# A change to a kernel

A Trainium2 kernel in raw Bass. Each change is traced through the code before it is run; then its result is given, and at the end why.

## The inputs

From the reference program:

~~~python
D_MODEL = 2048
BATCH = 1
SEQ = 256
DEPTH = 2
DEC_BATCH = 8
DEC_SEQ = 1
PAST_LEN = 2048
PAGE_SIZE = 128
RW_HD = 64
RW_W = D_MODEL // 4
RW_HEADS = RW_W // RW_HD
RW_LORA_W = 64
RW_LORA_A = 64
RW_LORA_V = 32
RW_LORA_G = 128
RW_P = 3 * RW_W + RW_LORA_W + RW_LORA_A + RW_LORA_G
RW_GN_EPS = 64e-5
RET_V = 128
RET_QK = 64
RET_W = 3 * D_MODEL // 8
RET_HEADS = RET_W // RET_V
RET_P = 2 * RET_HEADS * RET_QK + 2 * RET_W
ML_V = 128
ML_QK = 64
ML_W = D_MODEL - RW_W - RET_W
ML_HEADS = ML_W // ML_V
ML_P = 2 * ML_HEADS * ML_QK + 2 * ML_W + 2 * ML_HEADS
ML_GATE_CAP = 15.0
MIX_W = RW_W + RET_W + ML_W
P_TOTAL = RW_P + RET_P + ML_P
D_FF = ((8 * D_MODEL + 3 * 256 - 1) // (3 * 256)) * 256
CHUNK = 128
ROPE_BASE = 10000.0
LN_EPS = 1e-5
NORM_EPS = 1e-6
ALPHA = (2 * DEPTH) ** 0.25
BETA = (8 * DEPTH) ** -0.25
kernel_name = 'hymba_rwkv7_retnet_mlstm_step'
~~~

The reference program's inputs, by name, type and shape:

~~~text
x_prompt: float32 [1, 256, 2048]
x_sample: float32 [8, 1, 2048]
state_rw_shift: float32 [2, 8, 2048]
state_rw_wkv: float32 [2, 8, 8, 64, 64]
state_ret: float32 [2, 8, 6, 64, 128]
state_ml_c: float32 [2, 8, 6, 64, 128]
state_ml_n: float32 [2, 8, 6, 64]
state_ml_m: float32 [2, 8, 6]
ln0_g: float32 [2048]
ln0_b: float32 [2048]
w_in: float32 [2, 2048, 6412]
rw_mu: float32 [2, 1792]
rw_w0: float32 [2, 512]
rw_w2: float32 [2, 64, 512]
rw_a0: float32 [2, 512]
rw_a2: float32 [2, 64, 512]
rw_g2: float32 [2, 128, 512]
rw_kk: float32 [2, 512]
rw_ka: float32 [2, 512]
rw_rk: float32 [2, 512]
rw_lnx_g: float32 [2, 512]
rw_lnx_b: float32 [2, 512]
rw_v0: float32 [1, 512]
rw_v1: float32 [1, 2048, 32]
rw_vmu: float32 [1, 32]
rw_v2: float32 [1, 32, 512]
ml_ib: float32 [2, 6]
ml_fb: float32 [2, 6]
ml_norm: float32 [2, 768]
w_out: float32 [2, 2048, 2048]
ln1_g: float32 [2, 2048]
ln1_b: float32 [2, 2048]
w_gate: float32 [2, 2048, 5632]
w_up: float32 [2, 2048, 5632]
w_down: float32 [2, 5632, 2048]
ln2_g: float32 [2, 2048]
ln2_b: float32 [2, 2048]
~~~

## The kernel

This version passes the check below. Parts that the changes do not touch are left out, as marked.

~~~python
import numpy as np
import concourse.bass as bass
from concourse import mybir
F32 = mybir.dt.float32
F32R = mybir.dt.float32r
ALU = mybir.AluOpType
ACT = mybir.ActivationFunctionType
AX = mybir.AxisListType
D = 2048
SEQ, NS = 256, 8
T = SEQ + NS
TW = T + NS
TX = TW + 2
XW = -(-TX // 16) * 16
DEPTH = 2
KB = D // 128
# ... lines 17 to 31 left out
GC = 512
RING = 4
# ... lines 34 to 41 left out
TAIL = 12
# ... lines 43 to 51 left out
def constants():
    f = np.float32
    p, q = np.arange(128)[:, None], np.arange(128)[None, :]
    ident = (p == q)
# ... lines 56 to 63 left out
    masks = np.concatenate([strict, incl, neg] + [diagonal(m) for m in [first] + levels], 1).astype(f)
# ... lines 65 to 79 left out
    sel = np.zeros((32 + RW_HEADS, AH + 4, 128), f)
# ... lines 81 to 86 left out
    sums = np.concatenate([np.zeros((128, AH - 1)), np.ones((128, 1)), np.zeros((128, 127 + RW_HEADS - 2)),
                           head[:, None] == np.arange(2)[None], np.zeros((128, 126))], 1).astype(f)
    same = np.zeros((128, NS), f)
# ... lines 90 to 92 left out
    return {'c_mod8': mod8, 'c_base': base, 'c_ident2': ident2, 'c_masks': masks, 'c_rot': rot, 'c_ret': ret, 'c_gam': gam,
            'c_sel': sel.reshape(32 + RW_HEADS, -1), 'c_sums': sums}
def build(nc, a, o):
    mm, tr = nc.tensor.matmul, nc.tensor.transpose
    ds = bass.ds
    here = [-(-nc.sbuf_base // 32) * 32]
    def put(name, shape, dt=F32):
        n = int(np.prod(shape[1:])) * 4
        t = nc.alloc_sbuf_tensor_at(name, shape, dt, offset=here[0])
        here[0] += -(-n // 32) * 32
        return t
    x_at = here[0]
    xh = put("x_hi", [128, KB, XW], F32R)
    xl = put("x_lo", [128, KB, XW], F32R)
    raw = put("w_raw", [128, RING, 2, GC])
    wh = put("w_hi", [128, RING, 2, GC], F32R)
    wl = put("w_lo", [128, RING, 2, GC], F32R)
# ... lines 110 to 114 left out
    masks = put("masks", [128, 3 * 128 + 7 * 64])
    strict_incl, incl, neg = masks[:, 0:256], masks[:, 128:256], masks[:, 256:384]
    dmask = lambda i: masks[:, 384 + 64 * i:448 + 64 * i]
# ... lines 118 to 126 left out
    ident, halves, ones = (base[:, i, :] for i in range(3))
    arena = -(-here[0] // 64) * 64
    def at(name, off, shape, dt=F32):
        assert arena + off + int(np.prod(shape[1:])) * 4 <= nc.sbuf_usable_end, name
        return nc.alloc_sbuf_tensor_at(name, shape, dt, offset=arena + off)
    BLK, BLW = T * 4, TW * 4
# ... lines 133 to 154 left out
    F_R = 2 * FB * HW * 4
    F_SG = F_R + KB * BLK
    F_GU = F_SG + 4 * BLK
# ... lines 158 to 161 left out
    sg = at("sig_gate", F_SG, [128, 4, T])
# ... lines 163 to 171 left out
    P_LN = small[0]
    assert F_END + 1024 <= P_LN
    ln_s = little("ln_sum", [128, T])
    ln_m = little("ln_stat", [128, T])
    parts = at("row_parts", P_LN + T * 4, [128, T], F32R)
    prm_rows = [at("params_rows_first", F_SG, [PRM_ROWS, 128]), at("params_rows_next", F_R, [PRM_ROWS, 128])]
    prm0_tok = at("params0_rows", F_SG + 512, [32, 128])
# ... lines 179 to 211 left out
    shift_toks = [at("shift_rows_first", P_RET, [NS, D]), at("shift_rows_next", F_R + 512, [NS, D])]
    shift_out = at("shift_out", O_H + 2 * BLK, [1 + NS, D])
# ... lines 214 to 252 left out
    over_x = lambda name, off, shape: nc.alloc_sbuf_tensor_at(name, shape, F32, offset=x_at + off)
    X_L = KB * XW * 4
    gains = over_x("y_gains", 0, [128, 2, D])
    gains_s = at("y_gains_sample", F_END, [128, 2, 128])
    Y = over_x("y_tokens", X_L, [128, 2, D])
    ysm = over_x("y_sample_rows", X_L + 8 * D, [128, 128])
    ysq_s = over_x("y_sample_squares", X_L + 8 * D + 512, [128, 128])
    gcol = over_x("y_gain_columns", 8 * D, [128, 2, 128])
    mod8 = at("same_sample", P_LN, [128, 128])
    rsm = at("y_sample_columns", P_LN + 512, [128, 128])
    ycol = at("y_columns", P_LN + T * 4, [128, 46, 2])
# ... lines 264 to 272 stand in the diff
    xsq = at("x_sample_squares", 8 * D + 512, [128, 128])
    xcol = at("x_columns", 8 * D + 1024, [128, 64])
    st6 = xcol[:, 0:48].rearrange("p (t k) -> p t k", t=2)
    mv = xcol[:, 48:52].rearrange("p (t k) -> p t k", t=2)
    sd = xcol[:, 52:54]
    xm1, xnm, xm2, xsd = (xcol[:, 54 + i:55 + i] for i in range(4))
    sel_raw = at("selectors_loaded", P_RW, [128, AH + 4, 128])
    ps = nc.alloc_psum_tensor("psum", [128, 8, 512], F32)
# ... lines 281 to 286 left out
    S = Names()
# ... lines 288 to 316 left out
    def over(ap, n):
        return ap.unsqueeze(2).to_broadcast([ap.shape[0], ap.shape[1], n])
    def each(ap, m):
        return ap.unsqueeze(1).to_broadcast([ap.shape[0], m, ap.shape[1]])
# ... lines 321 to 326 left out
    def each2(ap, m):
        return ap.unsqueeze(1).unsqueeze(1).to_broadcast([ap.shape[0], m, 2, ap.shape[1]])
# ... lines 329 to 348 left out
        before = l * sum(width(p) - 1 for p in range(OPEN, IN_GROUPS + 4)) + sum(width(p) - 1 for p in range(OPEN, pos))
# ... lines 350 to 383 left out
    class Parts:
# ... lines 385 to 397 left out
        def to(self, name):
# ... lines 399 to 401 left out
            following = self.names.index(name) + 1
# ... lines 403 to 405 left out
    with block:
        @block.sync
        def _(sp):
# ... lines 409 to 412 left out
            def load(s, j, src, k0, c0):
                free(s)
                sp.dma_start(raw[:, j % RING, :, :], src[:, k0:k0 + 2, ds(c0, GC)]).then_inc(raw_loaded[j % RING], 16)
# ... lines 416 to 418 left out
            for l in range(DEPTH):
# ... lines 420 to 427 left out
                for i in range(8 * IN_GROUPS):
                    s, group, k = slab0(l, 'in') + i, IN_ORDER[i // 8], 2 * (i % 8)
                    if group == TAIL:
                        free(s)
                        rj, c0 = raw[:, s % RING], TAIL * GC
                        sp.dma_start(rj[:, :, 0:262], win[:, k:k + 2, c0:c0 + 262]).then_inc(raw_loaded[s % RING], 16)
                        sp.dma_start(rj[:, :, 288:294], win[:, k:k + 2, c0 + 262:c0 + 268]).then_inc(tail_loaded[s % RING], 16)
                        if l:
                            sp.dma_start(rj[:, :, 320:352], v1[:, k:k + 2, :]).then_inc(tail_loaded[s % RING], 16)
                    else:
                        load(s, s, win, k, GC * group)
# ... lines 439 to 482 left out
                for part in ((2, 3, 4, 0, 1), (5, 6, 7)):
                    for g in range(4):
                        for j in part:
                            load(s, s, wo, 2 * j, g * GC)
# ... lines 487 to 519 left out
                with sp.Fori(1, FF_GROUPS) as it:
                    for j in range(16):
                        load(it * 16 + (slab0(l, 'up') + j), j, wg if j < 8 else wu, 2 * (j % 8), it * GC)
                wd = a['w_down'][l].rearrange("(k p) n -> p k n", p=128)
                if l + 1 < DEPTH:
                    with sp.Fori(0, 2) as it:
                        for j in range(2 * DOWN_SLABS):
                            load(it * (2 * DOWN_SLABS) + (slab0(l, 'down') + j), j, wd, 2 * (j % DOWN_SLABS),
                                 it * (2 * GC) + GC * (j // DOWN_SLABS))
                else:
                    for j in range(4 * DOWN_SLABS):
                        load(slab0(l, 'down') + j, j, wd, 2 * (j % DOWN_SLABS), GC * (j // DOWN_SLABS))
                        if j == 28:
                            sp.wait_ge(S.x_taken, 3)
                            sp.dma_start(mod8[:, :], a['c_mod8']).then_inc(S.start_loaded, 16)
# ... lines 535 to 541 stand in the diff
                    sp.dma_start(o['y_sample'][:, 0, :].rearrange("s (b c) -> b s c", c=128), ysm[:, :]).then_inc(S.y_stored, 16)
                t, c = i // 4, GC * (i % 4)
                sp.wait_ge(S.ln_folded, 2 * DEPTH + i + (2 if i == 7 else 1))
                sp.dma_start(o['y_prompt'][0, 128 * t:128 * t + 128, c:c + GC], Y[:, t, c:c + GC]).then_inc(S.y_stored, 16)
            sp.wait_ge(S.y_stored, 16 * 9)
            sp.wait_ge(S.shift_stored, 32 * DEPTH)
            sp.wait_ge(S.rw_stored, 16 * 4 * DEPTH)
            sp.wait_ge(S.state_stored, 16 * 5 * DEPTH)
            sp.wait_ge(S.ml_stored, 16 * 10 * DEPTH)
        @block.tensor
        def _(pe):
# ... lines 553 to 634 left out
            def to_rows(src, n, w, bank0, sem):
                for b in range(n):
                    last = tr(ps[0:w, bank0 + b // 4, 128 * (b % 4):128 * (b % 4) + 128], src(b), ident)
                last.then_inc(sem, 1)
            def turn_layer(l, bank, c0):
                pe.wait_ge(S.prm_loaded, 16 * (13 * (l + 1) + l))
                pr = PRM_ROWS if l else PRM_ROWS - 4
                tr(ps[:, bank, c0:c0 + pr], prm_rows[l][0:pr, :], ident[0:pr, 0:pr])
                pe.wait_ge(S.shift_loaded, 16 * (l + 1))
                for b in range(KB):
                    last = tr(ps[:, bank + 1, c0 + 8 * b:c0 + 8 * b + 8], shift_toks[l][:, 128 * b:128 * b + 128],
                              ident[0:NS, 0:NS])
# ... lines 647 to 660 left out
            def turn_rows(blk, bank0, n):
                for b in range(n):
                    bank = ps[:, bank0 + b // 2, 256 * (b % 2):256 * (b % 2) + 256]
                    for t in range(2):
                        last = tr(bank[:, 128 * t:128 * t + 128], x_tok[:, t, 128 * (blk + b):128 * (blk + b) + 128], ident)
# ... lines 666 to 668 left out
            tr(ps[:, 0, 0:32], prm0_tok[:, :], ident[0:32, 0:32]).then_inc(S.prm0_turned, 1)
# ... lines 670 to 677 left out
            tr(ps[:, 1, 128:256], xs[:, :], ident).then_inc(S.x_turned, 1)
# ... lines 679 to 681 left out
            def attention(l, ml, n, bg):
# ... lines 683 to 686 left out
                for c in range(NCH):
# ... lines 688 to 692 left out
                    else:
                        pe.wait_ge(S.a_prepared, n + 1)
                        pe.wait_ge(S.bank_free, freed(l, IN_GROUPS - 1 if ml else IN_ORDER.index(6)))
                    for p in range(AP_):
                        tr(ps[:, 4, 128 * p:128 * p + 128], kw[:, p, CH * c:CH * c + CH], ident)
                    for h in range(AH):
                        last = tr(ps[:, 5 + h // 4, 128 * (h % 4):128 * (h % 4) + 128],
                                  vT(h)[:, CH * c:CH * c + CH], ident)
# ... lines 701 to 793 left out
            for l in range(DEPTH):
# ... lines 795 to 1001 left out
                for c in range(NCH):
                    tr(ps[:, 7, 8 * c:8 * c + AH], row(0)[:, CH * c:CH * c + CH], ident[0:AH, 0:AH])
# ... lines 1004 to 1017 left out
                tr(ps[0:AP_ * NS + AP_, 7, 0:128], mnf[:, :], ident).then_inc(S.state_turned, 1)
# ... lines 1019 to 1046 left out
            def turn(blk, bank0, n=4):
                for b in range(n):
                    for t in range(2):
                        last = tr(ps[:, bank0 + t, 128 * b:128 * b + 128], R[:, blk + b, 128 * t:128 * t + 128], ident)
                return last
            for j in range(YB):
# ... lines 1053 to 1055 left out
                if j in (30, 50, 74):
                    pe.wait_ge(S.evacuated, g0 + g)
                    last = turn(4 * (g - 1), 4 * ((g - 1) % 2))
                    if g == 3:
                        for i, name in enumerate(('ln2_g', 'ln2_b')):
                            last = tr(ps[:, 2, 128 * i:128 * i + 128], gcol[:, i, :], ident)
                    last.then_inc(S.y_turned, 1)
                if j in (2 * DOWN_SLABS, 3 * DOWN_SLABS):
                    pe.wait_ge(S.y_rows, g - 1)
                product(s + j, j, g0 + g, 2 * (j % DOWN_SLABS), FB - 1, hh, hl, T, setat=4 * (g % 2))
            pe.wait_ge(S.y_rows, 3)
            for n in range(4):
# ... lines 1068 to 1076 left out
                        mm(out, w0, hl[:, k, 0:T], start=False, stop=False)
                        last = mm(out, w0, hh[:, k, 0:T], start=False, stop=(k == FB - 1))
                last.then_inc(S.slab_used, 1)
                if n:
                    pe.wait_ge(S.ln_scaled, 10 * DEPTH + n)
                    if n == 3:
                        pe.wait_ge(S.y_rows, 4)
                    turn(11 + n, 2 * ((n - 1) % 2), 1).then_inc(S.y_turned, 1)
# ... lines 1085 to 1099 stand in the diff
            shifted(1)
            pe.wait_ge(S.ln_scaled, 10 * DEPTH + 5)
            tr(ps[:, 0, 128:256], rsm[:, :], ident).then_inc(S.y_turned, 1)
            shifted(2)
            shifted(3)
            for i, x in enumerate((sm1, sm2)):
                pe.wait_ge(S.ln_sum, 2 * DEPTH + 2 + i)
                mm(ps[:, 1, 128 + i:129 + i], mod8[:, :], x, start=True, stop=True).then_inc(S.ln_sum_all, 1)
# ... lines 1108 to 1110 left out
        def _(act):
            own = Own(act, S.act_steps)
            A = nc.scalar.activation
            def hi4(s0):
                for j in range(RING):
# ... lines 1116 to 1118 left out
                    A(wh[:, j, :, :], raw[:, j, :, :], ACT.Copy).then_inc(S.hi_ready, 1)
# ... lines 1120 to 1122 left out
            def hi1(s, turn=None):
# ... lines 1124 to 1127 left out
                A(wh[:, s % RING, :, :], raw[:, s % RING, :, :], ACT.Copy).then_inc(S.hi_ready, 1)
            def hi_in(l, i):
                turn = i // 4 - 2 * IN_ORDER.index(TAIL) if i < 8 * IN_GROUPS and IN_ORDER[i // 8] == TAIL else None
# ... lines 1131 to 1133 left out
            def behind(l, pos, plan_):
                def one(i):
                    at_, group = pos + i // 8, IN_ORDER[pos + i // 8]
                    for n in range(width(at_) if i % 8 == 7 else 0):
# ... lines 1138 to 1141 left out
                        if group < 3:
                            A(px[:, 4 * group + n, :], ps[:, n, 0:TW], ACT.Copy).then_inc(S.bank_free, 1)
                        elif group < 8:
                            A(pret[:, 4 * group - 14 + n, :], ps[:, n, 0:T], ACT.Copy).then_inc(S.bank_free, 1)
                        elif group == TAIL:
                            A(ptail[:, n, :], ps[:, n, 0:TW], ACT.Copy).then_inc(S.bank_free, 1)
                        else:
                            if group == 8 and n == 0:
                                act.wait_ge(S.a_done, 3 * l + 1)
                            A(pml[:, 4 * (group - 8) + n, :], ps[:, n, 0:T], ACT.Copy).then_inc(S.bank_free, 1)
# ... lines 1152 to 1154 left out
            act.dma_start(x_tok[:, 0:2, 0:D // 2], xp[:, :, 0:D // 2]).then_inc(S.x_loaded, 16)
            act.dma_start(x_tok[:, 0:2, D // 2:D], xp[:, :, D // 2:D]).then_inc(S.start_loaded, 16)
# ... lines 1157 to 1164 left out
            def early(n, s, gam_, bet_, ffn=None):
                def squares(q):
                    act.wait_ge(S.ln_centered, 4 * n + q + 1)
                    A(SQ[:, 4 * q:4 * q + 4, :], quarter(n, q), ACT.Square).then_inc(S.ln_squared, 1)
                def normal(i):
# ... lines 1170 to 1176 left out
                    A(xh[:, b0:b1, 0:T], Rp, ACT.Copy).then_inc(S.x_hi_ready, 1)
# ... lines 1178 to 1187 left out
                A(ln_m[:, :], ps[:, 5, 0:T], ACT.Sqrt, bias=eps[:, 0:1], scale=1.0 / D).then_inc(S.ln_std, 1)
# ... lines 1189 to 1207 left out
            def attention(l, ml, n, bg):
                for c in range(NCH):
                    bg.to(f'turn{c}')
                    act.wait_ge(S.a_turned, 2 * n + c + 1)
                    A(ktok[:, c, :], ps[:, 4, 0:384], ACT.Copy)
                    A(vtok[:, c, 0:512], ps[:, 5, :], ACT.Copy)
                    A(vtok[:, c, 512:768], ps[:, 6, 0:256], ACT.Copy).then_inc(S.a_tok, 1)
# ... lines 1215 to 1229 left out
                A(kst[:, :, :].rearrange("p a k -> p (a k)"), ps[:, 4, 0:128 * AP_], ACT.Copy).then_inc(S.a_kv_ready, 1)
# ... lines 1231 to 1258 left out
                if not ml:
                    act.wait_ge(S.bank_free, freed(l, IN_ORDER.index(7)))
                    A(rtmp[:, :, :], pret[:, 12:18, 0:T], ACT.Sigmoid).then_inc(S.a_gate, 1)
                if ml:
                    act.wait_ge(S.a_normed, n + 1)
                    A(oh[:, 10:14, :], ay[:, 0:4, :], ACT.Copy).then_inc(S.a_out_hi, 1)
                    bg.step()
                    act.wait_ge(S.a_out, n + 1)
                    A(oh[:, 14:16, :], ay[:, 4:6, :], ACT.Copy).then_inc(S.a_out_hi, 1)
                    bg.to('spread1')
                else:
# ... lines 1270 to 1272 left out
                    A(oh[:, 4:10, :], ay[:, :, :], ACT.Copy).then_inc(S.a_out_hi, 1)
# ... lines 1274 to 1279 left out
            act.dma_start(masks[:, :], a['c_masks']).then_inc(S.tables_loaded, 16)
# ... lines 1281 to 1284 left out
            def first_high(j):
                act.wait_ge(raw_loaded[j], 16)
                A(wh[:, j, :, :], raw[:, j, :, :], ACT.Copy).then_inc(S.hi_ready, 1)
# ... lines 1288 to 1294 left out
            def high_in(i):
                b0, b1 = PIECES[i]
                A(xh[:, b0:b1, 0:T], piece(0, i), ACT.Copy).then_inc(S.x_hi_ready, 1)
# ... lines 1298 to 1301 left out
            A(xsd, ps[:, 1, 1:2], ACT.Sqrt, bias=eps[:, 0:1], scale=1.0 / D).then_inc(S.ln_squared, 1)
            act.wait_ge(S.ln_centered, 1)
# ... lines 1304 to 1323 left out
            for l in range(DEPTH):
# ... lines 1325 to 1333 left out
                A(shift_out[:, :].rearrange("p (a b) -> p a b", a=4), ps[0:1 + NS, 4:8, :], ACT.Copy).then_inc(S.state_rows, 1)
# ... lines 1335 to 1349 left out
                A(gate[:, :, :], ps[:, 4:8, 0:T], ACT.Copy).then_inc(S.rw_g_taken, 1)
# ... lines 1351 to 1375 left out
                for c in range(NCH):
# ... lines 1377 to 1379 left out
                    A(tok[:, :, :], ps[:, 4:7, :], ACT.Copy).then_inc(S.rw_tok, 1)
                    for name in ('pairs', 'more', 'l'):
                        bg.to(f'{name}{c}')
                    if n == 0:
                        act.wait_ge(S.rw_v_mixed, 1)
                        A(vfirst[:, :, :], px[:, 8:12, 0:T], ACT.Copy).then_inc(S.rw_v_first, 1)
                    act.wait_ge(S.rw_l, n + 1)
                    for g, r in enumerate((upper, lower)):
                        last = A(pairs(lm[r, :, :]), halves_of(4, CH, RW_HEADS)[r, :, :, 64 * g:64 * g + 64], ACT.Copy)
                    last.then_inc(S.rw_l_kept, 1)
                    A(pairs(lmx[lower, :, :]), halves_of(4, CH, RW_HEADS)[lower, :, :, 0:64], ACT.Copy).then_inc(S.rw_l_kept, 1)
                    for lev in range(6):
                        bg.to(f'x{c}.{lev}')
                        for q in range(2):
# ... lines 1394 to 1397 left out
                            last = A(xm[r, hs, 0:w], ps[r, 4 + q, 0:4 * w].rearrange("p (h i) -> p h i", i=w), ACT.Copy)
                            if lev:
                                last = A(tm[r, hs, :], ps[r, 6 + q, 0:256].rearrange("p (h i) -> p h i", i=64), ACT.Copy)
# ... lines 1401 to 1404 left out
                    A(pairs(wsb[:, :].rearrange("p (h v) -> p h v", v=64)), halves_of(6, 64, RW_HEADS), ACT.Copy).then_inc(S.rw_w_kept, 1)
                    bg.to(f'u{c}')
                    act.wait_ge(S.rw_u, n + 1)
                    A(usb[:, :], ps[:, 4, :], ACT.Copy, scale=-1.0).then_inc(S.rw_u_kept, 1)
# ... lines 1409 to 1430 left out
                A(oh[:, 0:4, :], yt[:, :, :], ACT.Copy).then_inc(S.rw_out_hi, 1)
                def out_one(i):
                    q = i // 5
                    for n in range(4 if i % 5 == 4 else 0):
# ... lines 1435 to 1438 left out
                        A(R1[q][:, n, :], ps[:, n, 0:T], ACT.Copy).then_inc(S.bank_free, 1)
# ... lines 1440 to 1452 left out
                A(nrow[:, :], ps[0:AP_ * NS + AP_, 7, 0:128], ACT.Copy).then_inc(S.state_rows, 1)
# ... lines 1454 to 1474 left out
                else:
                    s = slab0(l, 'down')
                    for g, (j, m) in enumerate(((4, 28), (32, 20), (52, 24), (76, 12))):
# ... lines 1478 to 1482 left out
                        for t in range(2):
                            last = A(Y[:, t, GC * g:GC * g + GC], ps[:, 4 * (g % 2) + t, :], ACT.Copy)
                        if g == 2:
                            last = A(gains_s[:, :, :].rearrange("p a f -> p (a f)"), ps[:, 2, 0:256], ACT.Copy)
                        last.then_inc(S.y_rows, 1)
                    own(A(yroot, eps[:, 0:2], ACT.Sqrt))
            def last_rows(n):
                c = 3 * GC + 128 * n
                for t in range(2):
                    last = A(Y[:, t, c:c + 128], ps[:, 2 * (n % 2) + t, 0:128], ACT.Copy)
                last.then_inc(S.y_rows, 1)
            for n in range(3):
                act.wait_ge(S.y_turned, 4 + n)
                last_rows(n)
            act.wait_ge(S.ln_sum, 2 * DEPTH + 1)
# ... lines 1498 to 1504 stand in the diff
            own(A(nms, ps[:, 1, 128:129], ACT.Copy, scale=-1.0 / D))
            A(ysq_s[:, :], ysm[:, :], ACT.Square, bias=nms).then_inc(S.ln_squared, 1)
            act.wait_ge(S.ln_sum_all, 2 * DEPTH + 2)
            A(sds, ps[:, 1, 129:130], ACT.Sqrt, bias=eps[:, 0:1], scale=1.0 / D).then_inc(S.ln_std, 1)
        @block.vector
        def _(dve):
            v = nc.vector
            own = Own(dve, S.dve_steps)
            TT, TS, STT = v.tensor_tensor, v.tensor_scalar, v.scalar_tensor_tensor
# ... lines 1514 to 1520 left out
            def lo4(s0, slots=range(RING)):
                for j in slots:
                    dve.wait_ge(S.hi_ready, s0 + (j + 1))
                    TT(wl[:, j, :, :], raw[:, j, :, :], wh[:, j, :, :].bitcast(F32), ALU.subtract).then_inc(S.lo_ready, 1)
            def lo1(s):
                dve.wait_ge(S.hi_ready, s + 1)
                TT(wl[:, s % RING, :, :], raw[:, s % RING, :, :], wh[:, s % RING, :, :].bitcast(F32),
                   ALU.subtract).then_inc(S.lo_ready, 1)
            def out_part(l, i):
                s0, g0 = slab0(l, 'out'), group0(l, 'out')
                if i > 5 and i % 5 == 1 and i < OUT_A + 2:
                    q = (i - 6) // 5
                    dve.wait_ge(S.bank_free, freed(l, OUT_POS + q))
                    for x in (xh, xl):
                        own(STT(R1[q][:, :, :], x[:, 4 * q:4 * q + 4, 0:T].bitcast(F32), ALPHA, R1[q][:, :, :], ALU.mult, ALU.add))
# ... lines 1536 to 1548 left out
            def columns(src, at_):
                src = src.rearrange("p (c k) -> p k c", c=2)
                own(v.tensor_copy(xh[:, :, at_:at_ + 2], src))
                own(TT(xl[:, :, at_:at_ + 2], src, xh[:, :, at_:at_ + 2].bitcast(F32), ALU.subtract))
            def plain_low(n, q, gam_):
                dve.wait_ge(S.x_hi_ready, hi_ready0(n) + q + 1)
                for b in range(4):
                    last = STT(xl[:, 4 * q + b, 0:T], quarter(n, q)[:, b, :], gam_(4 * q + b), xh[:, 4 * q + b, 0:T].bitcast(F32),
                               ALU.mult, ALU.subtract)
                last.then_inc(S.x_ready, 1)
            def unmix(s, b0, g, z, more=None):
# ... lines 1560 to 1564 left out
                for b in range(4):
                    last = STT(z[:, b, :], ln_s[:, :], gwb[:, b, 0:1], ps[:, b0 + b, 0:T], ALU.mult, ALU.subtract)
                last.then_inc(S.evacuated, 1)
                dve.wait_ge(S.evacuated, g)
            def early(n, s, gam_, first, second, third):
# ... lines 1570 to 1573 left out
                own(TS(ln_s[:, :], ps[:, 4, 0:T], 1.0 / D, None, ALU.mult))
                for q in range(4):
                    Rq = quarter(n, q)
                    TT(Rq, Rq, each(ln_s[:, :], 4), ALU.subtract).then_inc(S.ln_centered, 1)
# ... lines 1578 to 1587 left out
                dve.wait_ge(S.ln_centered, 4 * n + 4)
# ... lines 1589 to 1591 left out
                def low(i):
                    b0, b1 = PIECES[i]
                    dve.wait_ge(S.x_hi_ready, hi_ready0(n) + 4 + i + 1)
                    TT(xl[:, b0:b1, 0:T], piece(n, i), xh[:, b0:b1, 0:T].bitcast(F32), ALU.subtract).then_inc(S.x_ready, 1)
# ... lines 1596 to 1619 left out
            def mix(l, b0, n, i):
                p, d = px[:, b0:b0 + n, :], diff[:, 0:n, :]
                if i == 0:
                    own(TT(d[:, :, 1:SEQ], p[:, :, 0:SEQ - 1], p[:, :, 1:SEQ], ALU.subtract))
                if i == 1:
                    own(TS(d[:, :, 0:1], p[:, :, 0:1], -1.0, None, ALU.mult))
                if i == 2:
                    own(TT(d[:, :, SEQ:T], p[:, :, T:TW], p[:, :, SEQ:T], ALU.subtract))
# ... lines 1628 to 1631 left out
            def behind_ret(l):
                r0 = 8 * IN_ORDER.index(0) - 8 * OPEN + 9
                def one(i):
# ... lines 1635 to 1638 left out
                    if i == r0:
                        dve.wait_ge(S.bank_free, freed(l, IN_ORDER.index(0)))
# ... lines 1641 to 1644 left out
            def residual_x(blk):
                Rb = R[:, blk:blk + 4, :]
                own(TS(Rb, xh[:, blk:blk + 4, 0:T].bitcast(F32), ALPHA, None, ALU.mult))
                own(STT(Rb, xl[:, blk:blk + 4, 0:T].bitcast(F32), ALPHA, Rb, ALU.mult, ALU.add))
# ... lines 1649 to 1654 left out
            def take_layer(l, bank, c0):
                dve.wait_ge(S.layer_turned, l + 1)
                npr = PRM_ROWS if l else PRM_ROWS - 4
                own(v.tensor_copy(prm2[:, l % 2, 0:npr], ps[:, bank, c0:c0 + npr]))
                sh = ps[:, bank + 1, c0:c0 + 128].rearrange("p (b s) -> p b s", s=NS)
                own(v.tensor_copy(xh[:, :, T:TW], sh))
                TT(xl[:, :, T:TW], sh, xh[:, :, T:TW].bitcast(F32), ALU.subtract).then_inc(S.layer_taken, 1)
# ... lines 1662 to 1668 left out
            def invert(n, sem):
# ... lines 1670 to 1672 left out
                TT(parts[32:32 + n, :], x, hi.bitcast(F32), ALU.subtract).then_inc(sem, 1)
            def attention(l, ml, n, bg):
# ... lines 1675 to 1692 left out
                of_head = pair(0, 2).unsqueeze(1).unsqueeze(3).to_broadcast([128, AP_, 2, NS])
                own(TT(ksp[:, :, :].rearrange("p a (e b) -> p a e b", b=NS), of_head,
                       k.unsqueeze(2).to_broadcast([128, AP_, 2, NS]), ALU.mult))
# ... lines 1696 to 1701 left out
                TT(vs[:, :, 2, :].rearrange("p a (e b) -> p a e b", b=NS), vsp,
                   vs[:, :, 0, :].bitcast(F32).rearrange("p a (e b) -> p a e b", b=NS), ALU.subtract).then_inc(S.a_kv_sample, 1)
# ... lines 1704 to 1731 left out
                for p in range(AP_):
# ... lines 1733 to 1738 left out
                    else:
                        STT(sam[:, p, :, :], sam[:, p, :, :], gam[:, p:p + 1], kv, ALU.mult, ALU.add).then_inc(S.a_pair_done, 1)
# ... lines 1741 to 1757 left out
                if ml:
# ... lines 1759 to 1768 left out
                    TS(mdn[:, :], mdn[:, :], 1e-36, None, ALU.max).then_inc(S.m_var, 1)
# ... lines 1770 to 1778 left out
                if ml:
                    TT(ay[:, 4:6, :], ay[:, 4:6, :], ps[:, 4:6, 0:T], ALU.mult).then_inc(S.a_out, 1)
                    bg.step()
                    for i, hs in enumerate((slice(0, 4), slice(4, 6))):
                        dve.wait_ge(S.a_out_hi, 3 * l + 2 + i)
                        TT(ol[:, 10 + hs.start:10 + hs.stop, :], ay[:, hs, :], oh[:, 10 + hs.start:10 + hs.stop, :].bitcast(F32),
                           ALU.subtract).then_inc(S.a_done, 1)
                    bg.to('spread1')
                else:
# ... lines 1788 to 1793 left out
                    TT(ol[:, 4:10, :], ay[:, :, :], oh[:, 4:10, :].bitcast(F32), ALU.subtract).then_inc(S.a_done, 1)
# ... lines 1795 to 1804 left out
            def low_in(i):
                b0, b1 = PIECES[i]
                dve.wait_ge(S.x_hi_ready, i + 1)
                TT(xl[:, b0:b1, 0:T], piece(0, i), xh[:, b0:b1, 0:T].bitcast(F32), ALU.subtract).then_inc(S.x_ready, 1)
# ... lines 1809 to 1820 left out
            last.then_inc(S.ln_centered, 1)
# ... lines 1822 to 1824 left out
            dve.sem_inc(S.ln_centered, 3)
# ... lines 1826 to 1829 left out
            TS(xs[:, :], xs[:, :], xnm, xsd, ALU.add, ALU.mult).then_inc(S.ln_scaled, 1)
# ... lines 1831 to 1850 left out
            for l in range(DEPTH):
# ... lines 1852 to 1909 left out
                dve.wait_ge(S.bank_free, freed(l, IN_ORDER.index(1)))
# ... lines 1911 to 1922 left out
                TS(namid[:, :, :], mid, DECAY, None, ALU.mult).then_inc(S.rw_cum, 1)
# ... lines 1924 to 1926 left out
                TS(ln_s[0:RW_HEADS, :], ps[0:RW_HEADS, 4, 0:T], 1e-24, None, ALU.max).then_inc(S.rw_kk_ss, 1)
# ... lines 1928 to 1938 left out
                if l:
                    dve.wait_ge(S.bank_free, freed(l, IN_ORDER.index(2)))
# ... lines 1941 to 1947 left out
                    dve.wait_ge(S.bank_free, freed(l, IN_ORDER.index(TAIL)))
# ... lines 1949 to 1951 left out
                    STT(ptail[r, 2, 0:T], diff[r, 0, :], vmu[r, :], ptail[r, 2, 0:T], ALU.mult, ALU.add).then_inc(S.rw_v_in, 1)
# ... lines 1953 to 1967 left out
                if l == 0:
                    dve.wait_ge(S.bank_free, freed(l, IN_ORDER.index(2)))
# ... lines 1970 to 1982 left out
                for c in range(NCH):
# ... lines 1984 to 2004 left out
                    STT(tm[:, :, :], tm[:, :, :], -1.0, each(ident2[:, :], RW_HEADS), ALU.mult, ALU.add).then_inc(S.rw_t_first, 1)
                    for lev in range(6):
# ... lines 2007 to 2017 left out
                        for q in range(2):
# ... lines 2019 to 2021 left out
                            if lev == 5:
                                yx = ps[upper, 6 + q, 0:256].rearrange("p (h i) -> p h i", i=64)
                                TS(ym[upper, hs, 64:128], yx, -1.0, None, ALU.mult).then_inc(S.rw_inverted, 1)
                            else:
                                yx = ps[:, 6 + q, 0:128].rearrange("p (h b i) -> p h b i", h=4, i=2 << lev)
                                y = ym[:, hs, 0:64].rearrange("p h (b t i) -> p h b t i", t=2, i=2 << lev)[:, :, :, 1, :]
                                TT(y, y, yx, ALU.subtract).then_inc(S.rw_masked, 1)
                    for name in ('w', 'u', 'out'):
# ... lines 2030 to 2033 left out
                        if c and name == 'w':
                            dve.wait_ge(S.bank_free, freed(l, IN_ORDER.index(TAIL)))
                            dve.wait_ge(S.mlb_loaded, 32 * (l + 1))
                            own(TS(mlb2[:, :], mlb[:, :], 1.0 / CAP, None, ALU.mult))
# ... lines 2038 to 2054 left out
                then(TT(srw[:, :, :, :], srw[:, :, :, :], wsam[:, :, :].unsqueeze(3).to_broadcast([128, 4, NS, 64]), ALU.mult))
# ... lines 2056 to 2060 left out
                own(TT(srw[:, :, :, :], srw[:, :, :, :], s1t[:, :, :, :], ALU.subtract))
# ... lines 2062 to 2072 left out
                STT(row(0), row(0), CAP, row(2), ALU.mult, ALU.subtract).then_inc(S.m_rows_c, 1)
# ... lines 2074 to 2085 left out
                for c in range(NCH):
                    cs = slice(CH * c, CH * c + CH)
                    then(v.tensor_tensor_scan(row(3)[:, cs], row(0)[:, cs], row(0)[:, cs], mcol[:, :] if c else 0.0, ALU.max, ALU.max))
                    if c + 1 < NCH:
                        then(TT(mcol[:, :], row(2)[:, CH * c + CH - 1:CH * c + CH], row(3)[:, CH * c + CH - 1:CH * c + CH], ALU.add))
                        then(v.tensor_copy(row(4)[:, CH * c + CH:CH * c + 2 * CH], mcol[:, :].to_broadcast([AH, CH])))
                TT(row(3)[:, SEQ:T], row(0)[:, SEQ:T], row(4)[:, SEQ:T], ALU.max).then_inc(S.m_rows_m, 1)
                own(TS(mparts[:, :, :], masks[:, 0:3 * T].rearrange("p (a t) -> p a t", t=T), 0.0, None, ALU.mult))
                bg.to('gn')
                dve.wait_ge(S.rw_gn_sum, 2 * l + 1)
                STT(yt[:, :, :], ps[:, 4:8, 0:T], -1.0 / RW_HD, yt[:, :, :], ALU.mult, ALU.add).then_inc(S.rw_gn_c, 1)
                dve.wait_ge(S.m_rows_m, l + 1)
                then(v.tensor_copy(mparts[0:AH, 0, :], row(3)))
                then(TT(mparts[32:32 + AH, 0, :], row(3), mparts[0:AH, 0, :].bitcast(F32), ALU.subtract))
# ... lines 2100 to 2102 left out
                for c in range(NCH):
                    cs = slice(CH * c, CH * c + CH)
                    then(TS(row(1)[:, cs], row(0)[:, cs], row(3)[:, CH * c + CH - 1:CH * c + CH], None, ALU.subtract))
                then(TT(row(1)[:, SEQ:T], row(0)[:, SEQ:T], row(3)[:, SEQ:T], ALU.subtract))
                TT(row(4), row(4), row(3), ALU.subtract).then_inc(S.m_rows_x, 1)
# ... lines 2108 to 2113 left out
                for b in range(4):
                    last = STT(yt[:, b, :], yt[:, b, :], col(l, 'rw_lnx_g', b), bonus[:, b, :], ALU.mult, ALU.add)
# ... lines 2116 to 2119 left out
                TT(ol[:, 0:4, :], yt[:, :, :], oh[:, 0:4, :].bitcast(F32), ALU.subtract).then_inc(S.rw_done, 1)
# ... lines 2121 to 2123 left out
                own(TS(pml[:, AP_:2 * AP_, 0:T], pml[:, AP_:2 * AP_, 0:T], 0.125, None, ALU.mult))
                dve.wait_ge(S.m_rows_e, l + 1)
                TT(mparts[32:32 + AH, 1, :], row(4), mparts[0:AH, 1, :].bitcast(F32), ALU.subtract)
                TT(mparts[32:32 + AH, 2, :], row(1), mparts[0:AH, 2, :].bitcast(F32), ALU.subtract).then_inc(S.m_rows_x, 1)
# ... lines 2128 to 2130 left out
                negm = neg.unsqueeze(1).unsqueeze(1).to_broadcast([128, AH, NCH, CH])
                TT(ssb[:, :, :, :].rearrange("p c h i -> p h c i"), negm,
                   ps[:, 4:7, :].rearrange("p a (e c i) -> p (a e) c i", c=NCH, i=CH), ALU.subtract).then_inc(S.m_exp_in, 1)
# ... lines 2134 to 2158 left out
                def gate_b():
                    dve.wait_ge(S.gate_sig, l * FF_GROUPS + 1)
                    for b in range(4):
                        last = STT(gu[:, b, :], gu[:, b, :], gwb[:, b, 1:2], sg[:, b, :], ALU.subtract, ALU.mult)
                    own(last)
                def up_a():
                    unmix(s1 + 16, 4, g1 + 2, sg)
                    own(TT(sg[:, :, :], sg[:, :, :], each(ln_m[:, :], 4), ALU.mult))
                    for b in range(4):
                        last = STT(gu[:, b, :], sg[:, b, :], gwb[:, b, 1:2], gu[:, b, :], ALU.subtract, ALU.mult)
# ... lines 2169 to 2172 left out
                    TT(hl[:, 0:4, 0:T], gu[:, :, :], hh[:, 0:4, 0:T].bitcast(F32), ALU.subtract).then_inc(S.hidden_ready, 1)
                early(2 * l + 1, s1, lambda b: col(l, 'ln1_g', b), gate_a, gate_b, up_a)
                dve.wait_ge(S.ml_stored, 160 * (l + 1))
                def hidden(it, turn=False):
# ... lines 2177 to 2192 left out
                    TT(hl[:, ds(it * 4, 4), 0:T], gu[:, :, :], hh[:, ds(it * 4, 4), 0:T].bitcast(F32), ALU.subtract).then_inc(S.hidden_ready, 1)
# ... lines 2194 to 2219 left out
                    columns(cols(l, 'ln2_g', 2 * KB), TW)
                    own(v.memset(gu[:, :, :], 0.0))
                    down(slab0(l, 'down'), 0, g, True)
                    down(slab0(l, 'down') + 2 * DOWN_SLABS, 8, g + 2, True)
            s, g0 = slab0(DEPTH - 1, 'down'), group0(DEPTH - 1, 'down')
            l = DEPTH - 1
            def gained(c0, c1):
# ... lines 2227 to 2233 stand in the diff
                    lo4(s + 44, range(3))
# ... lines 2235 to 2240 stand in the diff
                    own(last)
                if k in (20, 40, 64):
                    i = (20, 40, 64).index(k)
                    Rb = R[:, 4 * i:4 * i + 4, :]
# ... lines 2245 to 2254 stand in the diff
                    own(ins)
                    gained(GC * q, GC * q + GC)
            for n in range(4):
                dve.wait_ge(S.slab_used, s + YB + n + 1)
                Rb = R[:, 12 + n, :]
                TT(Rb, Rb, ps[:, 4 + n, 0:T], ALU.add).then_inc(S.ln_scaled, 1)
                if n == 2:
                    dve.wait_ge(S.y_rows, 5)
                    for t in range(2):
                        ins = v.bn_stats(yst[:, t, 18:24], Y[:, t, 3 * GC:3 * GC + 256])
                    own(ins)
                    gained(3 * GC, 3 * GC + 256)
            dve.wait_ge(S.y_rows, 6)
            for t in range(2):
                v.bn_stats(yst[:, t, 24:30], Y[:, t, 3 * GC + 256:3 * GC + 384])
            dve.wait_ge(S.y_turned, 7)
            for t in range(2):
                ins = v.bn_stats(yst[:, t, 30:36], ps[:, 2 + t, 0:128])
            own(ins)
            for t in range(2):
                last = v.bn_aggr(ymv[:, t, :], yst[:, t, :])
            last.then_inc(S.ln_sum, 1)
            dve.wait_ge(S.ln_scaled, 10 * DEPTH + 4)
# ... lines 2278 to 2284 stand in the diff
                t, c = i // 4, GC * (i % 4)
                dve.wait_ge(S.y_turned, (9, 10, 12, 13, 14, 15, 16, 17)[i])
                STT(Y[:, t, c:c + GC], Y[:, t, c:c + GC], ysd[:, t:t + 1], ps[:, 4 + i % 4, :], ALU.mult, ALU.add).then_inc(S.ln_folded, 1)
                if i == 1:
                    dve.wait_ge(S.y_rows, 9)
                    v.tensor_reduce(sm1, ysm[:, :], AX.X, ALU.add).then_inc(S.ln_sum, 1)
                if i == 3:
                    dve.wait_ge(S.ln_squared, 8 * DEPTH + 1)
                    v.tensor_reduce(sm2, ysq_s[:, :], AX.X, ALU.add).then_inc(S.ln_sum, 1)
                if i == 6:
                    dve.wait_ge(S.ln_std, 2 * DEPTH + 2)
                    own(v.reciprocal(sds, sds))
                    own(STT(ysm[:, :], ysm[:, :], nms, gains_s[:, 0, :], ALU.add, ALU.mult))
                    STT(ysm[:, :], ysm[:, :], sds, gains_s[:, 1, :], ALU.mult, ALU.add).then_inc(S.ln_folded, 1)
# ... lines 2299 to 2302 left out
_OUTS = [('y_prompt', (1, SEQ, D)), ('y_sample', (NS, 1, D)),
         ('p_shift', (DEPTH, 1, D)), ('p_wkv', (DEPTH, 1, RW_HEADS, RW_HD, RW_HD)), ('p_ret', (DEPTH, 1, AH, 64, AV)),
         ('p_mlc', (DEPTH, 1, AH, 64, AV)), ('p_mln', (DEPTH, 1, AH, 64)), ('p_mlm', (DEPTH, 1, AH)),
         ('s_shift', (DEPTH, NS, D)), ('s_wkv', (DEPTH, NS, RW_HEADS, RW_HD, RW_HD)), ('s_ret', (DEPTH, NS, AH, 64, AV)),
# ... lines 2307 to 2322 left out
~~~

## The check

Each version is built for the chip and then run in the instruction-level simulator with its race detector on. The run must end, and the outputs must be finite and agree with the reference within bounds. A version can fail by a data race, a semaphore race, a deadlock, NaN or inf, wrong values, a read of memory that it has not written, or a refusal by the build. The simulator fills memory that was never written with NaN and refuses most reads of bytes that still belong to an earlier tile. The race detector takes semaphore waits and drains, with what follows from them, as order. Queue order serves between TensorE's matmuls and transposes, except in the row-tile case below; on another engine it does not order a compute instruction's write after an earlier compute instruction's read, whatever the distance. It also counts as data races, when nothing orders them, two engines on one PSUM bank and 32-partition quadrant, reads included; two matmuls from different row tiles of one tiling mode into one bank and quadrant; and two Pool instructions in which different Q7 cores both read or both write the same 16 partitions, the cores being counted from each operand's start partition. A wait on an engine's compute instruction covers its earlier compute instructions. Most reads of SBUF or PSUM bytes last written under another tensor's name are refused, padding included.

## Change 1, to the kernel above

~~~diff
--- before.py
+++ after.py
@@ -264,9 +264,13 @@
     yst = ycol[:, 0:36, :].rearrange("p a b -> p (a b)").rearrange("p (t k) -> p t k", t=2)
     ymv, ysd, yroot = ycol[:, 36:38, :], ycol[:, 38, :], ycol[:, 39, :]
     sm1, nms, sm2, sds = (ycol[:, 40 + i, 0:1] for i in range(4))
-    ymr = ycol[:, 44:46, :]
-    yrow = over_x("y_mean_rows", 8 * D + 1024, [2, 256])
-    gain_rows = at("y_gain_rows", F_SG, [2, D])
+    nmr = ycol[:, 44, :]
+    ymr = at("y_mean_columns", P_LN + T * 4 + 384, [128, 2, 35], F32R)
+    nhi = at("y_mean_rounded", P_LN + T * 4 + 704, [128, 2], F32R)
+    yrow = nc.alloc_sbuf_tensor_at("y_mean_rows", [35, 256], F32R, offset=x_at + 8 * D + 1024)
+    gain_raw = at("y_gain_rows", F_SG, [35, D])
+    gain_rows = at("y_gain_parts", F_SG, [35, D], F32R)
+    gain_hi = nc.alloc_sbuf_tensor_at("y_gain_rounded", [35, GC], F32R, offset=x_at + X_L + 12 * GC)
     YB = 4 * DOWN_SLABS - 4
     x_tok = at("x_rows", 0, [128, 2, D])
     xs = at("x_sample_rows", 8 * D, [128, 128])
@@ -535,7 +539,8 @@
                             for i, name in enumerate(('ln2_g', 'ln2_b')):
                                 row_ = a[name][l].rearrange("(o d) -> o d", o=1).to_broadcast([128, D])
                                 sp.dma_start(gains[:, i, :], row_).then_inc(S.start_loaded, 16)
-                                sp.dma_start(gain_rows[i:i + 1, :], a[name][l].rearrange("(o d) -> o d", o=1)).then_inc(S.start_loaded, 16)
+                                for r in ((0, 2, 32, 34), (1, 33))[i]:
+                                    sp.dma_start(gain_raw[r:r + 1, :], a[name][l].rearrange("(o d) -> o d", o=1)).then_inc(S.start_loaded, 16)
             for i in range(8):
                 if i == 7:
                     sp.wait_ge(S.ln_folded, 2 * DEPTH + 8)
@@ -1085,15 +1090,15 @@
             pe.wait_ge(S.ln_scaled, 10 * DEPTH + 4)
             pe.wait_ge(S.y_rows, 5)
             turn(15, 2, 1).then_inc(S.y_turned, 1)
-            pe.wait_ge(S.start_loaded, 128)
+            pe.wait_ge(S.start_loaded, 192)
             def shifted(i):
                 if i >= 4:
                     pe.wait_ge(S.ln_folded, 2 * DEPTH + i - 3)
-                mm(ps[:, 4 + i % 4, :], yrow[0:2, 128 * (i // 4):128 * (i // 4) + 128], gain_rows[0:2, GC * (i % 4):GC * (i % 4) + GC],
+                mm(ps[:, 4 + i % 4, :], yrow[:, 128 * (i // 4):128 * (i // 4) + 128], gain_rows[:, GC * (i % 4):GC * (i % 4) + GC],
                    start=True, stop=True).then_inc(S.y_turned, 1)
             pe.wait_ge(S.ln_centered, 8 * DEPTH + 1)
             for t in range(2):
-                last = tr(ps[0:2, 1, 256 + 128 * t:384 + 128 * t], ymr[:, t, :], ident)
+                last = tr(ps[0:35, 1, 256 + 128 * t:384 + 128 * t], ymr[:, t, :].bitcast(F32), ident)
             last.then_inc(S.y_turned, 1)
             pe.wait_ge(S.y_rows, 8)
             shifted(0)
@@ -1498,7 +1503,7 @@
             A(ysd, ymv[:, :, 1], ACT.Sqrt, bias=eps[:, 0:1]).then_inc(S.ln_std, 1)
             last_rows(3)
             act.wait_ge(S.y_turned, 8)
-            A(yrow[0:2, :], ps[0:2, 1, 256:512], ACT.Copy).then_inc(S.y_rows, 1)
+            A(yrow[:, :], ps[0:35, 1, 256:512], ACT.Copy).then_inc(S.y_rows, 1)
             act.wait_ge(S.y_turned, 11)
             A(ysm[:, :], ps[:, 0, 128:256], ACT.Copy).then_inc(S.y_rows, 1)
             act.wait_ge(S.ln_sum_all, 2 * DEPTH + 1)
@@ -2227,7 +2232,14 @@
                 for t in range(2):
                     last = TT(Y[:, t, c0:c1], Y[:, t, c0:c1], gains[:, 0, c0:c1], ALU.mult)
                 own(last)
-            own(v.memset(ymr[:, :, 1], 1.0))
+            over2 = lambda x: x.unsqueeze(2).to_broadcast([128, 2, 2])
+            def gain_parts(c0):
+                own(v.tensor_copy(gain_hi[32:35, :], gain_raw[32:35, c0:c0 + GC]))
+                v.tensor_copy(gain_rows[0:3, c0:c0 + GC], gain_raw[0:3, c0:c0 + GC])
+                own(TT(gain_rows[32:35, c0:c0 + GC], gain_raw[32:35, c0:c0 + GC], gain_hi[32:35, :].bitcast(F32), ALU.subtract))
+            zeros = masks[:, 0:70].rearrange("p (t k) -> p t k", t=2)
+            own(TS(ymr[:, :, :], zeros, 0.0, None, ALU.mult))
+            own(TS(ymr[:, :, 1:34:32], zeros[:, :, 0:2], 0.0, 1.0, ALU.mult, ALU.add))
             for k in range(4, 4 * DOWN_SLABS, 4):
                 lo4(s + k, (3,) if k == 44 else range(RING))
                 if k == 40:
@@ -2235,6 +2247,8 @@
                 if k <= 16:
                     residual_x(k - 4)
                 if k == 16:
+                    for c0 in range(0, D, GC):
+                        own(TS(gain_rows[:, c0:c0 + GC], masks[0:35, 0:GC], 0.0, None, ALU.mult))
                     dve.sem_inc(S.x_taken, 1)
                     for i, name in enumerate(('ln2_g', 'ln2_b')):
                         last = v.tensor_copy(gcol[:, i, :].rearrange("p (b s) -> p b s", s=NS), over(cols(l, name, KB), NS))
@@ -2245,10 +2259,12 @@
                     dve.wait_ge(S.slab_used, s + DOWN_SLABS * (i + 1))
                     TT(Rb, Rb, ps[:, 4 * (i % 2):4 * (i % 2) + 4, 0:T], ALU.add).then_inc(S.evacuated, 1)
                     dve.wait_ge(S.evacuated, g0 + i + 1)
+                if k in (52, 56, 60, 72):
+                    gain_parts(GC * (52, 56, 60, 72).index(k))
                 if k in (48, 68, 80):
                     q = (48, 68, 80).index(k)
                     if q == 0:
-                        dve.wait_ge(S.start_loaded, 128)
+                        dve.wait_ge(S.start_loaded, 192)
                     dve.wait_ge(S.y_rows, q + 1)
                     for t in range(2):
                         ins = v.bn_stats(yst[:, t, 6 * q:6 * q + 6], Y[:, t, GC * q:GC * q + GC])
@@ -2278,7 +2294,10 @@
             v.tensor_copy(rsm[:, :].rearrange("p (b s) -> p b s", s=NS), R[:, :, SEQ:T]).then_inc(S.ln_scaled, 1)
             dve.wait_ge(S.ln_std, 2 * DEPTH + 1)
             own(v.reciprocal(ysd, ysd))
-            STT(ymr[:, :, 0], ymv[:, :, 0], -1.0, ysd, ALU.mult, ALU.mult).then_inc(S.ln_centered, 1)
+            own(STT(nmr, ymv[:, :, 0], -1.0, ysd, ALU.mult, ALU.mult))
+            own(v.tensor_copy(nhi[:, :], nmr))
+            v.tensor_copy(ymr[:, :, 0:33:32], over2(nhi[:, :].bitcast(F32)))
+            TT(ymr[:, :, 2:35:32], over2(nmr), over2(nhi[:, :].bitcast(F32)), ALU.subtract).then_inc(S.ln_centered, 1)
             dve.wait_ge(S.y_rows, 7)
             gained(3 * GC + 256, 4 * GC)
             for i in range(8):
~~~

### Trace

**Step 1. The hunks.**
- Hunk 1: `nmr` takes `ycol[:, 44, :]`. New F32R tensors are `ymr` [128, 2, 35], `nhi`, `yrow` [35, 256], `gain_rows` and `gain_hi`. `gain_raw` (F32) shares `F_SG` with `gain_rows`.
- Hunk 2: six row DMAs into `gain_raw` replace two, on `S.start_loaded`.
- Hunk 3: the PE wait goes from 128 to 192, `shifted` contracts over 35 rows in F32R, and the transposes write `ps[0:35, 1, 256:512]`.
- Hunk 4: ACT copies 35 partitions of bank 1 into `yrow`.
- Hunk 5: `gain_parts` is defined, and `ymr` is zeroed with ones in columns 1 and 33.
- Hunk 6: `gain_rows` is zeroed at `k == 16`, before `S.x_taken`.
- Hunk 7: `gain_parts` runs at k = 52, 56, 60, 72, and the DVE wait becomes 192.
- Hunk 8: `nmr` is split into high and low parts in `ymr`; `S.ln_centered` moves to the last TT.

**Step 2. Does 192 match the DMA count?** The old block issued `mod8` plus 2 × 2 DMAs, which is 80, so 128 implies 48 from earlier. The new block issues 1 + 2 + 4 + 2 = 9 DMAs, which is 144, and 48 + 144 = 192. The Trainium skill, "DMA: Bandwidth & Descriptors", warns that a partial count on a shared semaphore proves nothing. Both printed waits use the full count. Any other waiter would stand in left-out lines.

**Step 3. Addresses.** T = 264, TX = 274, XW = 288, so `X_L` = 16 × 288 × 4 = 18432.
- `yrow` spans 17408 to 18432, after `gcol` (16384 to 17408) and ending where `Y` starts.
- `ycol` takes 368 bytes from `P_LN + 1056`. `ymr` takes 384 to 664 and `nhi` 704 to 712. All lie inside the 1056 bytes of `parts` and are disjoint.
- The gain tensors keep 8192 bytes per partition at `F_SG`; `R` ends at `F_SG` if it starts at `F_R`, as `F_SG = F_R + KB * BLK` suggests.
- `gain_hi` spans `X_L` + 6144 to 8192, which is `Y[:, 0, 1536:2048]`.

No space is added.

**Step 4. Does `gain_hi` collide with `Y`?** The DVE writes and reads `gain_hi[32:35]` last at k = 72, ending in `own(TT(...))`. ACT's `g` loop lists four entries, but PE raises `S.y_turned` three times in its loop. `last_rows(0)` waits for 4, and the DVE waits `S.y_rows` 5 for columns 1536 to 1792. So three increments precede `last_rows`, and columns 1536 onward are first written there. `last_rows(0)` follows `turn(12, ...)`, which waits `S.ln_scaled` 21, a DVE increment issued after the k loop. That wait covers the last read of `gain_hi`. Columns 1536 to 2048 of `Y` are then all rewritten under `Y`'s name before `bn_stats` or `gained` reads them. The earlier tenant `xl` was last read by `residual_x(12)` at k = 16 under `own`.

**Step 5. Two names on `F_SG`: is any byte read under the wrong one?**
- k = 16: partitions 0 to 34, all 2048 columns, are written as `gain_rows`.
- The DMAs write rows 0, 1, 2, 32, 33, 34 as `gain_raw`.
- k = 52: columns 0:512 of those rows are read as `gain_raw` and rewritten as `gain_rows`. k = 56, 60 and 72 do 512, 1024 and 1536, and no chunk is visited twice.
- `shifted` reads rows 0 to 34 as `gain_rows`: six rewritten rows and 29 zero rows.

Each read meets its own name.

**Step 6. Are zeroing, DMAs and reads ordered?** The four zeroing TS are each under `own`, then `dve.sem_inc(S.x_taken, 1)` follows. SP waits `S.x_taken` 3 before the DMAs. The body of `Own` and the other increments are left out; the printed use is that `own` precedes dependent reads, and this increment is what releases `xh` to the `gains` DMA. The DVE waits 192 at k = 48, before the first `gain_parts` at 52. Inside `gain_parts`, the bare `tensor_copy` touches partitions 0:3 and the TT touches 32:35. The TT's `own` covers both before the next call rewrites `gain_hi`. PE reads only after `S.ln_centered` 17.

**Step 7. Does zeroing overwrite `sg` or `gu` under a live reader?** The range covers `sg` (4224 bytes) and the start of `F_GU`. The last printed reader is the DVE's `TT(hl..., gu, hh...)`. The owned `residual_x` instructions come between it and the zeroing, and a wait on them covers it. That TT reads `hh`, so it follows the producer of `hh`; those waits are left out. The same cover applies to the zeroing of `ymr` only through earlier waits such as those behind `lo4`, also left out. It writes inside the 1056 bytes of `parts` in which `ycol` already lives, beside `ycol` and not on it.

**Step 8. Can `masks × 0` give NaN?** `masks[0:35, 0:512]` includes `neg` in columns 256:384, whose definition is left out. The printed line `TS(mparts, masks[:, 0:3 * T], 0.0, ...)` multiplies the same columns on all partitions by zero, and only rows 0:AH and 32:32+AH of `mparts` are rewritten. An infinite `neg` would leave NaN in the rows between. `neg` is therefore taken as finite. `zeros` uses columns 0:70 of `strict`.

**Step 9. Values.** `0:33:32` gives columns 0 and 32 (n_hi), `1:34:32` gives 1 and 33 (1.0), and `2:35:32` gives 2 and 34 (n_lo). Gain rows 0, 1, 2 hold g_hi, b_hi, g_hi, and rows 32, 33, 34 hold g_lo, b_lo, g_lo. The sum is (n_hi + n_lo)(g_hi + g_lo) + b_hi + b_lo, the old n·g + b. Rows 3 to 31 are zero on both sides.

**Step 10. Hunk 8's neighbours.** `nmr` and `nhi` are owned before use. The copy and the TT write different columns of `ymr` and only read `nhi`. The increment on the TT covers the copy, and the count stays 17.

**Step 11. Bank 1 now reaches quadrant 1.** Its previous reader is `last_rows(2)`, which raises `S.y_rows` to 6. The DVE waits for 6 before raising `S.ln_centered` 17, which PE awaits. ACT reads after `S.y_turned` 8. The later `mod8` matmuls into bank 1 follow `pe.wait_ge(S.y_rows, 8)`. `last_rows(3)` reads banks 2 and 3. All `shifted` matmuls start at partition 0, one row tile.

**Step 12. Legality.** Both SBUF inputs of the `gain_parts` TT start at partition 32, as the Trainium skill, "VectorE: DVE Perf Modes", requires. The DMAs are F32 to F32, with no cast on SP. Both matmul operands are F32R and are written by engines under F32R names. The output is 512 columns, one bank. On a 35-row float32r contraction the Trainium skill does not say, so a small build risk stays open.

**Step 13. Forecast.** No traced place leads to a fault. The riskiest new accesses are the `gain_raw`/`gain_rows` alias, closed by the owned zeroing before `dve.sem_inc(S.x_taken, 1)` and the 192 wait at k = 48, and `gain_hi` inside `Y`, closed by PE's `S.ln_scaled` 21 wait. The residual risks are a refusal of the 35-row F32R matmul, then an unordered write in steps 6 and 7. The version should pass.

Verdict before the run: it passes the check (chance of passing: 80 in 100).

### Result

The version passed the check. It also gave the right result on a Trainium2 chip.

## Why change 1 passed

A near version read memory that it had not written, or went out of bounds:

~~~text
RuntimeError: Attempt to read data for sbuf tensor y_gain_rows_176 (id: 133) accessed memory that's potentially conflicting with
  - y_gain_parts_177 (line 131, 
~~~

From that version to this one:

~~~diff
--- before.py
+++ after.py
@@ -2235,7 +2235,7 @@
             over2 = lambda x: x.unsqueeze(2).to_broadcast([128, 2, 2])
             def gain_parts(c0):
-                own(v.tensor_copy(gain_hi[:, :], gain_raw[:, c0:c0 + GC]))
+                own(v.tensor_copy(gain_hi[32:35, :], gain_raw[32:35, c0:c0 + GC]))
+                v.tensor_copy(gain_rows[0:3, c0:c0 + GC], gain_raw[0:3, c0:c0 + GC])
                 own(TT(gain_rows[32:35, c0:c0 + GC], gain_raw[32:35, c0:c0 + GC], gain_hi[32:35, :].bitcast(F32), ALU.subtract))
-                own(v.tensor_copy(gain_rows[0:3, c0:c0 + GC], gain_hi[0:3, :].bitcast(F32)))
             zeros = masks[:, 0:70].rearrange("p (t k) -> p t k", t=2)
             own(TS(ymr[:, :, :], zeros, 0.0, None, ALU.mult))
~~~

The weakest place is the alias at `F_SG`, where `gain_raw` (tensor `y_gain_rows`) and `gain_rows` (tensor `y_gain_parts`) cover the same bytes. At `k == 16` the DVE zeroes all 35 partitions under the name `gain_rows`. The six DMAs then write only rows 0, 2, 32, 34, 1 and 33 under `gain_raw`. Rows 3 to 31, 29 of them, still belong to `gain_rows`.

The check's rule decides it: most reads of SBUF bytes last written under another tensor's name are refused. The near version began `gain_parts` with `v.tensor_copy(gain_hi[:, :], gain_raw[:, c0:c0 + GC])`, which reads all 35 rows as `gain_raw`, the 29 zeroed rows among them. Its message names that pair, a read of `y_gain_rows_176` conflicting with `y_gain_parts_177`. It does not name the instruction, but this copy is the one differing line that reads those rows.

This version reads only `gain_raw[32:35, c0:c0 + GC]` and `gain_raw[0:3, c0:c0 + GC]`, exactly the rows the DMAs filled. Each column chunk is read in one `gain_parts` call, at k = 52, 56, 60 or 72, its rows always before they are rewritten as `gain_rows`. `shifted` reads all 35 rows under `gain_rows`. The near version's extra rows held zeros and fed rows of `gain_hi` that its later lines never read.

The trace in hindsight. Step 5 decided it: it tracked rows 0, 1, 2, 32, 33, 34 under each name and found every `gain_raw` read confined to them. Steps 2, 3, 6, 7 and 8 rested on left-out lines: the earlier 48 on `S.start_loaded`, the place of `R`, the body of `Own`, the waits behind `lo4`, and a finite `neg`. The pass settles the ordering doubts of steps 6 and 7 for the race detector, and finite outputs settle step 8. The build and the chip run settle step 12's 35-row float32r matmul.

To carry over. When a change puts two tensor names on the same SBUF bytes and fills them partly under each, list row by row which name wrote last, and check that every full slice such as `[:, c0:c0 + GC]` reads only rows written under its own name.
